# Rework of the dilated-group key layout and score computation in the second attention branch (`Turn.add`, new `k_sides`, `unit_b`)

A Trainium2 kernel in Tile, reviewed for correctness before it was run.

## The reference

~~~python
import jax, jax.numpy as jnp
from jax import lax
import numpy as np
D_MODEL = 1024
BATCH = 1
SEQ = 512
DEPTH = 1
HEAD_DIM = 64
ROT_DIM = HEAD_DIM // 4
ROPE_THETA = 500000.0
BLOCK = 128
A_Q_HEADS = 16
A_KV_HEADS = 4
A_WINDOW = 128
B_GROUPS = ((128, 1), (512, 4), (2048, 16))
B_NG = len(B_GROUPS)
B_HEADS_PER_GROUP = 4
B_HEADS = B_NG * B_HEADS_PER_GROUP
A_Q_W = A_Q_HEADS * HEAD_DIM
A_KV_W = A_KV_HEADS * HEAD_DIM
B_W = B_HEADS * HEAD_DIM
SPLITS = (A_Q_W, A_Q_W + A_KV_W, A_Q_W + 2 * A_KV_W, A_Q_W + 2 * A_KV_W + B_W, A_Q_W + 2 * A_KV_W + 2 * B_W)
IN_W = A_Q_W + 2 * A_KV_W + 3 * B_W
A_OUT_W = A_Q_W
B_OUT_W = B_HEADS_PER_GROUP * HEAD_DIM
N_BRANCH = 2
D_FF = ((8 * D_MODEL // 3 + 255) // 256) * 256
DN_ALPHA = (2 * DEPTH) ** 0.25
DN_BETA = (8 * DEPTH) ** -0.25
LN_EPS = 1e-5
NEG = -1e30
kernel_name = "hybrid_gated_window_dilated_encoder_layer"
def layer_norm(x, g, b):
    xf = x.astype(jnp.float32)
    mu = xf.mean(-1, keepdims=True)
    var = jnp.square(xf - mu).mean(-1, keepdims=True)
    return ((xf - mu) * lax.rsqrt(var + LN_EPS) * g.astype(jnp.float32) + b.astype(jnp.float32)).astype(x.dtype)
def rope_partial(t, pos):
    half = ROT_DIM // 2
    inv = ROPE_THETA ** (-jnp.arange(half, dtype=jnp.float32) / half)
    ang = pos.astype(jnp.float32)[:, None] * inv[None, :]
    cos = jnp.cos(ang)[None, :, None, :].astype(t.dtype)
    sin = jnp.sin(ang)[None, :, None, :].astype(t.dtype)
    t1, t2, tp = t[..., :half], t[..., half:ROT_DIM], t[..., ROT_DIM:]
    return jnp.concatenate([t1 * cos - t2 * sin, t1 * sin + t2 * cos, tp], axis=-1)
def windowed_gqa_sink(q, k, v, sink):
    b, s, hq, dh = q.shape
    hkv = k.shape[2]
    g = hq // hkv
    nb = s // BLOCK
    pad = ((0, 0), (BLOCK, BLOCK), (0, 0), (0, 0))
    kp = jnp.pad(k, pad)
    vp = jnp.pad(v, pad)
    qg = q.reshape(b, s, hkv, g, dh)
    sk = sink.astype(jnp.float32).reshape(1, hkv, g, 1)
    scale = dh ** -0.5
    def block(i):
        start = i * BLOCK
        qb = lax.dynamic_slice_in_dim(qg, start, BLOCK, axis=1)
        kb = lax.dynamic_slice_in_dim(kp, start, 3 * BLOCK, axis=1)
        vb = lax.dynamic_slice_in_dim(vp, start, 3 * BLOCK, axis=1)
        qpos = start + jnp.arange(BLOCK)
        kpos = start - BLOCK + jnp.arange(3 * BLOCK)
        valid = (jnp.abs(kpos[None, :] - qpos[:, None]) <= A_WINDOW) & ((kpos >= 0) & (kpos < s))[None, :]
        sc = jnp.einsum('bqkgd,bskd->bkgqs', qb, kb).astype(jnp.float32) * scale
        sc = jnp.where(valid, sc, NEG)
        m = jnp.maximum(sc.max(-1), sk)
        p = jnp.exp(sc - m[..., None])
        den = p.sum(-1) + jnp.exp(sk - m)
        o = jnp.einsum('bkgqs,bskd->bqkgd', p, vb.astype(jnp.float32))
        o = o / den.transpose(0, 3, 1, 2)[..., None]
        return o.reshape(b, BLOCK, hq * dh)
    out = lax.map(block, jnp.arange(nb))
    return out.transpose(1, 0, 2, 3).reshape(b, s, hq * dh)
def dilated_mixture(q, k, v):
    b, s, ng, hg, dh = q.shape
    nb = s // BLOCK
    scale = dh ** -0.5
    qs = [q[:, :, gi] for gi in range(ng)]
    ks = [k[:, :, gi] for gi in range(ng)]
    vs = [v[:, :, gi] for gi in range(ng)]
    def block(i):
        start = i * BLOCK
        qpos = start + jnp.arange(BLOCK)
        outs, maxs, dens = [], [], []
        for gi, (w, d) in enumerate(B_GROUPS):
            n_side = (w // 2) // d
            offs = jnp.arange(-n_side, n_side + 1) * d
            idx = qpos[:, None] + offs[None, :]
            valid = (idx >= 0) & (idx < s)
            idx_c = jnp.clip(idx, 0, s - 1)
            qb = lax.dynamic_slice_in_dim(qs[gi], start, BLOCK, axis=1)
            kb = jnp.take(ks[gi], idx_c, axis=1)
            vb = jnp.take(vs[gi], idx_c, axis=1)
            sc = jnp.einsum('bqhd,bqjhd->bhqj', qb, kb).astype(jnp.float32) * scale
            sc = jnp.where(valid[None, None], sc, NEG)
            m = sc.max(-1)
            p = jnp.exp(sc - m[..., None])
            l = p.sum(-1)
            o = jnp.einsum('bhqj,bqjhd->bqhd', p, vb.astype(jnp.float32)) / l.transpose(0, 2, 1)[..., None]
            outs.append(o)
            maxs.append(m)
            dens.append(l)
        m_all = jnp.stack(maxs)
        l_all = jnp.stack(dens)
        wts = l_all * jnp.exp(m_all - m_all.max(0, keepdims=True))
        wts = wts / wts.sum(0, keepdims=True)
        o = (wts.transpose(0, 1, 3, 2)[..., None] * jnp.stack(outs)).sum(0)
        return o.reshape(b, BLOCK, hg * dh)
    out = lax.map(block, jnp.arange(nb))
    return out.transpose(1, 0, 2, 3).reshape(b, s, hg * dh)
def setup_inputs(seed: int = 0) -> dict:
    key = jax.random.key(seed)
    ks = jax.random.split(key, 16)
    f32 = jnp.float32
    n = lambda k, shape, sc: jax.random.normal(k, shape, f32) * sc
    x = jax.random.normal(ks[0], (BATCH, SEQ, D_MODEL), f32)
    w_in = n(ks[1], (DEPTH, D_MODEL, IN_W), D_MODEL ** -0.5)
    col_scale = np.ones((IN_W,), np.float32)
    col_scale[SPLITS[1]:SPLITS[2]] = DN_BETA
    col_scale[SPLITS[4]:] = DN_BETA
    w_in = w_in * jnp.asarray(col_scale)
    a_sink = n(ks[2], (DEPTH, A_Q_HEADS), 0.5)
    w_gate = n(ks[3], (DEPTH, D_MODEL, N_BRANCH * D_MODEL), D_MODEL ** -0.5)
    b_gate = n(ks[4], (DEPTH, N_BRANCH * D_MODEL), 0.1)
    w_br_a = n(ks[5], (DEPTH, A_OUT_W, D_MODEL), A_OUT_W ** -0.5)
    w_br_b = n(ks[6], (DEPTH, B_OUT_W, D_MODEL), B_OUT_W ** -0.5)
    w_out = n(ks[7], (DEPTH, D_MODEL, D_MODEL), DN_BETA * D_MODEL ** -0.5)
    ln1_g = 1.0 + n(ks[8], (DEPTH, D_MODEL), 0.02)
    ln1_b = n(ks[9], (DEPTH, D_MODEL), 0.02)
    w_ff_gate = n(ks[10], (DEPTH, D_MODEL, D_FF), D_MODEL ** -0.5)
    w_ff_up = n(ks[11], (DEPTH, D_MODEL, D_FF), D_MODEL ** -0.5)
    w_ff_down = n(ks[12], (DEPTH, D_FF, D_MODEL), DN_BETA * D_FF ** -0.5)
    ln2_g = 1.0 + n(ks[13], (DEPTH, D_MODEL), 0.02)
    ln2_b = n(ks[14], (DEPTH, D_MODEL), 0.02)
    return {"x": x, "w_in": w_in, "a_sink": a_sink, "w_gate": w_gate, "b_gate": b_gate,
            "w_br_a": w_br_a, "w_br_b": w_br_b, "w_out": w_out, "ln1_g": ln1_g, "ln1_b": ln1_b,
            "w_ff_gate": w_ff_gate, "w_ff_up": w_ff_up, "w_ff_down": w_ff_down,
            "ln2_g": ln2_g, "ln2_b": ln2_b}
def reference(x, w_in, a_sink, w_gate, b_gate, w_br_a, w_br_b, w_out, ln1_g, ln1_b,
              w_ff_gate, w_ff_up, w_ff_down, ln2_g, ln2_b):
    b, s, _ = x.shape
    pos = jnp.arange(s)
    h = x
    for l in range(DEPTH):
        proj = h @ w_in[l]
        qa, ka, va, qb, kb, vb = jnp.split(proj, SPLITS, axis=-1)
        qa = rope_partial(qa.reshape(b, s, A_Q_HEADS, HEAD_DIM), pos)
        ka = rope_partial(ka.reshape(b, s, A_KV_HEADS, HEAD_DIM), pos)
        va = va.reshape(b, s, A_KV_HEADS, HEAD_DIM)
        qb = rope_partial(qb.reshape(b, s, B_HEADS, HEAD_DIM), pos).reshape(b, s, B_NG, B_HEADS_PER_GROUP, HEAD_DIM)
        kb = rope_partial(kb.reshape(b, s, B_HEADS, HEAD_DIM), pos).reshape(b, s, B_NG, B_HEADS_PER_GROUP, HEAD_DIM)
        vb = vb.reshape(b, s, B_NG, B_HEADS_PER_GROUP, HEAD_DIM)
        o_a = windowed_gqa_sink(qa, ka, va, a_sink[l]).astype(h.dtype)
        o_b = dilated_mixture(qb, kb, vb).astype(h.dtype)
        gates = jax.nn.sigmoid(h @ w_gate[l] + b_gate[l])
        g_a, g_b = jnp.split(gates, N_BRANCH, axis=-1)
        mixed = g_a * (o_a @ w_br_a[l]) + g_b * (o_b @ w_br_b[l])
        y = mixed @ w_out[l]
        h = layer_norm(DN_ALPHA * h + y, ln1_g[l], ln1_b[l])
        f = (jax.nn.silu(h @ w_ff_gate[l]) * (h @ w_ff_up[l])) @ w_ff_down[l]
        h = layer_norm(DN_ALPHA * h + f, ln2_g[l], ln2_b[l])
    return h
_drawn_inputs = setup_inputs
def setup_inputs(seed=0):
    import zlib
    import numpy as np
    out = dict(_drawn_inputs(seed))
    spreads = {}
    factors = {'a_sink': 28.054,
     'w_gate': 5.626,
     'b_gate': 33.163,
     'w_br_a': 2.975,
     'w_br_b': 3.147,
     'ln1_g': 2.879,
     'ln1_b': 2.736,
     'ln2_g': 7.546,
     'ln2_b': 7.888}
    for name, (base, spread) in spreads.items():
        noise = np.random.default_rng([zlib.crc32(name.encode()), seed]).standard_normal(out[name].shape)
        drawn = base * np.exp(spread * noise) if base else spread * noise
        out[name] = __import__('jax').numpy.asarray(drawn.astype(out[name].dtype))
    for name, factor in factors.items():
        out[name] = (out[name] * factor).astype(out[name].dtype)
    return out
~~~

## The kernel before

This version passed the check below.

Parts that the change does not touch are left out, as marked.

~~~python
import heapq
from collections import deque
from contextlib import ExitStack
import concourse.bass as bass
import concourse.tile as tile
from concourse import mybir
from concourse._compat import with_exitstack
F32 = mybir.dt.float32
F32R = mybir.dt.float32r
BF16 = mybir.dt.bfloat16
AF = mybir.ActivationFunctionType
ALU = mybir.AluOpType
P = 128
S = 512
D = 1024
KD = D // P
DFF = 2816
NFF = DFF // P
NR = 4
ALPHA = 2.0 ** 0.25
LN_EPS = 1e-5
BIG = 3.0e38
U_KA = 0
U_QA = U_KA + 2
U_VA = U_QA + 8
U_QKB = U_VA + 2
U_V0 = U_QKB + 12
U_VB = U_V0 + 2
U_GATE = U_VB + 4
U_BRA = U_GATE + 16
U_BRB = U_BRA + 8
U_OUT = U_BRB + 2
U_FF = U_OUT + 8
U_DOWN = U_FF + 2 * NFF
N_UNITS = U_DOWN + NFF
PE, ACT, DVE, POOL, SP = "PE", "ACT", "DVE", "POOL", "SP"
HOP, HOP_PE, SAME = 0.20, 0.33, 0.11
BIAS = 0.2
SPARE, SPARE2 = 18, 8
BRANCHES = "a0 a1 a2 b0 a3 b1 b2 a4 b3 b4 a5 b5 b6 a6 b7 a7"
N_BEGIN = 2
N_HALF = 3
N_LAST1, N_LAST = 5, 4
BANKS = dict(dense=3, s=2, tb=2, o=1, d=8)
UNITS = 2
SPIN = 4
CUTS = ((0, 128), (128, 256), (256, 512))
FIRST = {("k", 0): (-1000, -998.2, -997.2), ("q", 0): (-998.8, -998.1, -997.1), ("v", 0): (-998.7, -998, -997),
# ... lines 49 to 52 left out
STEPS = {6 * c + f: [(c, n) for n in ns] for c in range(3)
         for f, ns in ((6, (0, 1)), (7, (2,)), (8, (3,)), (9, (4,)), (10, (5,)), (11, (6,))) if 6 * c + f < 22}
STEPS[21] = [(2, 4), (2, 5), (2, 6)]
ORDER = """
# ... lines 57 to 70 left out
class Program:
# ... lines 72 to 137 left out
    def run(self):
# ... lines 139 to 143 left out
        dma = [0.0, 0.0]
        def add(o):
            heapq.heappush(times, o.ready)
            for e, _ in o.alts:
# ... lines 148 to 233 left out
    def stuck(self, pending):
        raise RuntimeError("no operation can go on: " + str(self.used) + str(
            {e: [(o.prio, [b.keys for b in o.bufs if b.tile is None]) for o in v[:6]]
             for e, v in pending.items()}))
def act(n, psum=False, extra=0):
    return (0.052 if psum else 0.094) + 0.000833 * n + 0.093 * extra
def dve(n, fast=False, extra=0.0):
    return 0.069 + (0.00074 if fast else 0.00104) * n + extra
def pe(n):
    return max(0.11, 0.0133 + n / 2400)
@with_exitstack
def hybrid_layer(ctx: ExitStack, tc: tile.TileContext, wpack, xT, xtok, sink, bgate,
# ... lines 246 to 248 left out
    slab = ctx.enter_context(tc.tile_pool(name="slab", bufs=1))
    dram = ctx.enter_context(tc.tile_pool(name="dram", bufs=1, space=bass.MemoryType.DRAM))
    psum = ctx.enter_context(tc.tile_pool(name="psum", bufs=8, space=bass.MemoryType.PSUM))
    N_SLOT = 85 - 2 * N_TWO
# ... lines 253 to 261 left out
    def slot(dt=F32, cls=None):
        cls = cls or "gen"
        return Buf("slot", cls, lambda: slab.tile([P, S], dt, tag="slab", bufs=N_SLOT, name=name("sl")))
    def bank(cls):
        return Buf("bank", cls, lambda: psum.tile([P, S], F32, tag="bank", bufs=8, name=name("ps")))
    def two(dt=F32R):
        return Buf("two", None, lambda: slab.tile([P, 2, S], dt, tag="two", bufs=N_TWO, name=name("tw")))
    def x4():
        return Buf("x4", None, lambda: slab.tile([P, 4, S], F32R, tag="x4", bufs=4, name=name("x4")))
    def stats():
        return Buf("st", None, lambda: slab.tile([P, 96], F32, tag="st", bufs=4, name=name("st")))
    def fixed(shape, nm):
        b = Buf("fixed", None, None)
        b.tile = slab.tile(shape, F32, tag=nm, bufs=1, name=nm)
        return b
    def copy(eng, dst, src):
        if eng == ACT:
            nc.scalar.activation(dst, src, AF.Copy)
# ... lines 280 to 295 left out
    LOOK, LOOK_E, LOOK_W, LOOK_U, LOOK_T = 130.0, 80.0, 30.0, 15.0, (-300.0, -118.0, -114.5, -108.0)
# ... lines 297 to 331 left out
    warm = slab.tile([P, S], BF16, tag="warm", bufs=1, name="warm")
    warmb = Buf("fixed", None, None)
    warmb.tile = warm
    op([(DVE, 0.3)], lambda e: nc.vector.memset(warm, 0.0), writes=[warmb], abs_prio=-2000)
    wps = bank("tb")
    def spin(e):
        for i in range(2):
            mm(wps.t, warm[:, :P], warm, start=True, stop=True)
    for i in range(SPIN):
        op([(PE, 0.86)], spin, reads=[warmb], writes=[wps], abs_prio=-2000 + i)
    xh4, xl4 = [x4(), x4()], [x4(), x4()]
    xh = [lambda k=k: xh4[k // 4].t[:, k % 4] for k in range(KD)]
# ... lines 344 to 350 left out
    for j in range(KD):
        st, ap = slot(F32, "xs"), FIRST["x"][j]
        load(st, xT[j], abs_prio=ap)
        th, tl = xtok_of(j)
        op(cp_alts(S), lambda e, j=j, st=st: copy(e, xh[j](), st.t), reads=[st], writes=[th], abs_prio=ap)
        op([(DVE, dve(S))], lambda e, j=j, st=st: nc.vector.tensor_tensor(
            xl[j](), st.t, f32(xh[j]()), op=ALU.subtract), reads=[st, th], writes=[tl], abs_prio=ap)
    cosT, sinT, mA, mB = slot(), slot(), slot(), slot()
    for t_, src, ap in ((cosT, ropec, -119.5), (sinT, ropes, -119.4)):
        for i in range(8):
            op([(POOL, 1.0)], lambda e, t_=t_, i=i, src=src: nc.gpsimd.dma_start(t_.t[16 * i:16 * i + 16], src[0:16]),
               writes=[(t_, i)], abs_prio=ap, moves=0.1)
    load(mA, maska, abs_prio=-119.3, dst=lambda: mA.t[:, :384])
# ... lines 364 to 369 left out
    def feat_k(ps, wu, k, mov, toks, nk=KD, col=None, n0=0, n1=S):
        j, c = col(k) if col else (k // 4, (k % 4) * P)
        wh, wl = wu[j]
        mh, ml = mov[0][k], mov[1][k]
        def go(e):
            a, b = wh.t[:, c:c + P], wl.t[:, c:c + P]
            x0, x1 = mh()[:, n0:n1], ml()[:, n0:n1]
            o = ps.t[:, n0:n1]
            mm(o, a, x0, start=(k == 0), stop=False)
            mm(o, a, x1, start=False, stop=False)
            mm(o, b, x0, start=False, stop=(k == nk - 1))
        op([(PE, 3 * pe(n1 - n0))], go, reads=[wtok(wh, c), wtok(wl, c), *toks(k)], writes=[ps])
        pr.T += 3 * pe(n1 - n0)
    XM = (xh, xl)
    def feat_x(ps, wu):
        for k in range(KD):
            feat_k(ps, wu, k, XM, xtok_of)
    EV, NOW = -100.0, -300.0
    SHUF = [*range(8, 16), *range(0, 8), *range(24, 32), *range(16, 24)]
    class Turn:
        def __init__(self):
            self.m, self.t = [], slot()
        def add(self, ps, post, *args):
            raw, n = slot(), len(self.m)
            op(cp_alts(S, True), lambda e: copy(e, raw.t, ps.t), reads=[ps], writes=[raw], prio=EV)
            for hh in range(2):
                op([(SP, 0.1)], lambda e, a=64 * hh, d=32 * n + 16 * hh: nc.sync.dma_start(
                    self.t.t[d:d + 16], raw.t[a:a + 16]), reads=[raw], writes=[(self.t, n, hh)], prio=EV)
            heads = [tuple(slot(F32R) for _ in range(1 + (post is k_post))) for _ in range(2)]
            self.m.append((raw, heads, post, args))
            return [post.head(h, hh, *args) for hh, h in enumerate(heads)]
        def turn(self):
            n = len(self.m)
            t, w = self.t, slot()
            r = slice(0, 32 * n)
            toks = [(t, i, hh) for i in range(n) for hh in range(2)]
            op([(DVE, dve(S, extra=0.03))], lambda e: nc.vector.stream_shuffle(w.t[r], t.t[r], SHUF), reads=toks,
               writes=[w], prio=EV)
            op([(DVE, dve(S))], lambda e: nc.vector.tensor_tensor(t.t[r], t.t[r], cosT.t[r], op=ALU.mult),
               reads=[*toks, *[(cosT, i) for i in range(8)]], writes=[t], prio=EV)
            op([(DVE, dve(S))], lambda e: nc.vector.tensor_tensor(w.t[r], w.t[r], sinT.t[r], op=ALU.mult),
               reads=[w, *[(sinT, i) for i in range(8)]], writes=[w], prio=EV)
            op([(DVE, dve(S))], lambda e: nc.vector.tensor_tensor(t.t[r], t.t[r], w.t[r], op=ALU.add),
               reads=[t, w], writes=[t], prio=EV)
            for i, (raw, heads, post, args) in enumerate(self.m):
                for hh in range(2):
                    op([(SP, 0.1)], lambda e, raw=raw, a=64 * hh, d=32 * i + 16 * hh: nc.sync.dma_start(
                        raw.t[a:a + 16], t.t[d:d + 16]), reads=[t, raw], writes=[(raw, hh)], prio=EV)
                post(raw, heads, *args)
    def view(ap, nt, src):
        if nt == 0:
            return ap
        if src:
            return ap.rearrange("p (r t i) -> p t r i", r=4, t=nt)
        return ap.rearrange("p (t r i) -> p t r i", r=4, t=nt)
    def q_post(R, heads, nt, kv_half):
        for hh in range(2):
            a = 64 * hh
            hr = 64 * kv_half[hh]
            lr = 64 - hr
            t, = heads[hh]
            op(cp64(), lambda e, t=t, a=a, hr=hr: copy(
                e, view(t.t[hr:hr + 64], nt, False), view(R.t[a:a + 64], nt, True)),
               reads=[R, (R, hh)], writes=[(t, "h"), (t, "room")], prio=EV)
            op([(DVE, dve(S, extra=0.11))], lambda e, t=t, a=a, hr=hr, lr=lr: nc.vector.tensor_tensor(
                view(t.t[lr:lr + 64], nt, False), view(R.t[a:a + 64], nt, True),
                view(f32(t.t[hr:hr + 64]), nt, False), op=ALU.subtract),
               reads=[R, (R, hh), (t, "h")], writes=[(t, "l")], prio=EV)
    q_post.head = lambda h, hh, nt, kv_half: (h[0], 64 * kv_half[hh])
    def k_post(R, heads, nt):
        for hh in range(2):
            a, c = 64 * hh, 64 - 64 * hh
            t, kl = heads[hh]
            for d, key in ((a, "h"), (c, "d")):
                op(cp64(), lambda e, t=t, a=a, d=d: copy(
                    e, view(t.t[d:d + 64], nt, False), view(R.t[a:a + 64], nt, True)),
                   reads=[R, (R, hh)], writes=[(t, key), (kl, "room" + key)], prio=EV)
            op([(DVE, dve(S, extra=0.11))], lambda e, t=t, kl=kl, a=a: nc.vector.tensor_tensor(
                view(kl.t[a:a + 64], nt, False), view(R.t[a:a + 64], nt, True),
                view(f32(t.t[a:a + 64]), nt, False), op=ALU.subtract),
               reads=[R, (R, hh), (t, "h")], writes=[(kl, "h")], prio=EV)
            op(cp64(), lambda e, kl=kl, a=a, c=c: copy(e, kl.t[c:c + 64], f32(kl.t[a:a + 64])),
               reads=[(kl, "h")], writes=[(kl, "d")], prio=EV)
    k_post.head = lambda h, hh, nt: h
    def scores(o_of, q, qc, k, kc, n):
        (qt, hr), (kt, kl) = q, k
        def go():
            o = o_of()
            mm(o, qt.t[:, qc:qc + P], kt.t[:, kc:kc + n], start=True, stop=False, skip_group_check=True)
            mm(o, qt.t[:, qc:qc + P], kl.t[:, kc:kc + n], start=False, stop=True, skip_group_check=True)
        return go, [(qt, "h"), (qt, "l"), (kt, "h"), (kt, "d"), (kl, "h"), (kl, "d")]
    def turned_values(u, nt, turn_by=0, done=None):
        src = []
        w = S // nt
        for i in range(2):
            ps = done
            if i or not done:
                ps = bank("dense")
                feat_x(ps, unit(u + i))
            t = slot()
            def evac(e, t=t, ps=ps):
                s = view(ps.t, nt, True)
                if turn_by:
                    copy(e, view(t.t[:, turn_by * w:], nt - turn_by, False), s[:, :nt - turn_by])
                    copy(e, view(t.t[:, :turn_by * w], turn_by, False), s[:, nt - turn_by:])
                else:
                    copy(e, view(t.t, nt, False), s)
            op(cp_alts(S, True), evac, reads=[ps], writes=[t], prio=EV)
            src.append(t)
        res = []
        for b in range(NR):
            pb = bank("tb")
            def turn(e, pb=pb, b=b):
                for i in range(2):
                    nc.tensor.transpose(pb.t[:, i * P:(i + 1) * P], src[i].t[:, b * P:(b + 1) * P], ident.t)
            op([(PE, 0.22)], turn, reads=[*src, ident], writes=[pb])
            res.append(value_split(pb))
        return res
    def value_split(pb, c0=0):
        t = slot(F32R)
        v = lambda: t.t.rearrange("p (h c) -> p h c", h=4)
        s = lambda: pb.t[:, c0:c0 + 256].rearrange("p (h c) -> p h c", h=4)
        op(cp_alts(256, True), lambda e: copy(e, v()[:, :, 0:64], s()), reads=[pb],
           writes=[(t, "h"), (t, "room")], prio=EV)
        op([(DVE, dve(256))], lambda e: nc.vector.tensor_tensor(
            v()[:, :, 64:128], s(), f32(v()[:, :, 0:64]), op=ALU.subtract),
           reads=[pb, (t, "h")], writes=[(t, "l")], prio=EV)
        return t
    def vtok(t):
        return [(t, "h"), (t, "l")]
    def token_values():
        parts_ = []
        for k in range(KD):
# ... lines 503 to 506 left out
            split(st, h, l, prio=-LOOK, hold=[(l, "room")])
            parts_.append((h, l))
        res = ([], [])
        for r in range(NR):
            ps = bank("dense")
            for k in range(KD):
                wh, wl = parts_[k]
                def go(e, ps=ps, k=k, wh=wh, wl=wl, r=r):
                    a, b = xh[k]()[:, r * P:(r + 1) * P], xl[k]()[:, r * P:(r + 1) * P]
                    mm(ps.t, a, wh.t, start=(k == 0), stop=False)
                    mm(ps.t, a, wl.t, start=False, stop=False)
                    mm(ps.t, b, wh.t, start=False, stop=(k == KD - 1))
# ... lines 519 to 524 left out
    def normalise(p_of, tok, n, f_of, ftok):
        def go(e):
            if e == ACT:
                nc.scalar.activation(p_of(), p_of(), AF.Copy, scale=f_of())
# ... lines 529 to 531 left out
    def turned_probs(srcs, toks):
        pb = bank("tb")
        def go(e):
            for i, s in enumerate(srcs):
                nc.tensor.transpose(pb.t[:, i * P:(i + 1) * P], s(), ident.t)
        op([(PE, 0.37)], go, reads=[*toks, ident], writes=[pb])
        h, l = slot(F32R, "att"), slot(F32R, "att")
        op(cp_alts(S, True), lambda e: copy(e, h.t, pb.t), reads=[pb], writes=[h, (l, "room")])
        op([(DVE, dve(S))], lambda e: nc.vector.tensor_tensor(l.t, pb.t, f32(h.t), op=ALU.subtract),
           reads=[pb, h], writes=[l])
        return h, l
    oa2 = [two(F32) for _ in range(4)]
    obT = [slot(F32, "res") for _ in range(2)]
    def unit_a(g, b, qs, kk, vs):
# ... lines 546 to 548 left out
        U = Buf("unit", None, lambda: True)
        st = stats()
        ps_ = []
        for h in range(4):
            sb, p = bank("s"), slot(F32, "att")
            ps_.append(p)
            go, toks = scores(lambda sb=sb: sb.t[:, :n], qs[h], b * P, kk, kbs[0] * P, n)
            op([(PE, 2 * pe(n))], lambda e, go=go: go(), reads=toks + ([(U, 0)] if h else []),
               writes=[sb] + ([] if h else [(U, 0)]))
            c = 4 * g + h
            op([(POOL, 0.13)], lambda e, p=p, c=c: nc.gpsimd.tensor_copy(p.t[:, n:n + 1], nsink.t[:, c:c + 1]),
               reads=[nsink, (U, 0)], writes=[(p, "s")])
            op([(DVE, dve(n, extra=0.06))], lambda e, p=p, sb=sb, c=c, h=h: nc.vector.tensor_tensor_reduce(
                out=p.t[:, :n], in0=sb.t[:, :n], in1=mA.t[:, m0:m0 + n], scale=-0.125,
                scalar=nsink.t[:, c:c + 1], op0=ALU.add, op1=ALU.min, accum_out=st.t[:, h:h + 1]),
               reads=[sb, mA, nsink, (p, "s")], writes=[p, (st, "m", h)])
            exps.append(op([(ACT, act(n + 1, extra=2))], lambda e, p=p, h=h: nc.scalar.activation(
                p.t[:, :n + 1], p.t[:, :n + 1], AF.Exp, bias=st.t[:, h:h + 1], scale=-1.0,
                accum_out=st.t[:, 4 + h:5 + h]), reads=[p, (st, "m", h)], writes=[p, (st, "l", h)]))
        op([(DVE, 0.12)], lambda e: nc.vector.reciprocal(st.t[:, 8:12], st.t[:, 4:8]),
           reads=[(st, "l", h) for h in range(4)], writes=[(st, "r")])
        for h in range(4):
            normalise(lambda h=h: ps_[h].t[:, :n], ps_[h], n, lambda h=h: st.t[:, 8 + h:9 + h], (st, "r"))
        o = bank("o")
        for j, kb in enumerate(kbs):
            hh, ll = turned_probs([lambda h=h, j=j: ps_[h].t[:, j * P:(j + 1) * P] for h in range(4)], ps_)
            def pv(e, j=j, kb=kb, hh=hh, ll=ll):
                v = vs[kb].t.rearrange("p (h c) -> p h c", h=4)[:, g, :]
                mm(o.t, v, hh.t, start=(j == 0), stop=False)
                mm(o.t, v, ll.t, start=False, stop=(j == len(kbs) - 1))
            op([(PE, 2 * pe(S))], pv, reads=[hh, ll, *vtok(vs[kb])], writes=[o])
        t = slot(F32, "att")
        op(cp_alts(S, True), lambda e: copy(e, t.t[0:64], o.t[64:128]), reads=[o], writes=[t])
        def add(e):
            for a in range(2):
                dst = oa2[g].t[64 * a:64 * a + 64].rearrange("p m (r t i) -> p m r t i", r=4, t=4)[:, :, :, b]
                x, y = [v[0:64].rearrange("p (m a r i) -> p m a r i", m=2, a=2, r=4)[:, :, a] for v in (o.t, t.t)]
                nc.vector.tensor_tensor(dst, x, y, op=ALU.add)
        lasts.append(op([(DVE, 0.67)], add, reads=[o, t, (U, 0)], writes=[(oa2[g], b)]))
    def unit_b(hs, q, k, v0, v1, v2):
        U = Buf("unit", None, lambda: True)
        st = stats()
        pn = [slot(F32, "att"), slot(F32, "att")]
        pd = [slot(F32, "att"), slot(F32, "att")]
        win = [(64, 256), (0, 256), (0, 256), (0, 192)]
        def zero(e):
            nc.gpsimd.memset(pn[0].t[:, 0:64], 0.0)
            nc.gpsimd.memset(pn[1].t[:, 448:512], 0.0)
        op([(POOL, 0.3)], zero, reads=[(q[2][0], "l"), (k[2][1], "d")], writes=[(pn[0], "z"), (pn[1], "z"), (U, 0)])
        for half in range(2):
            sb = bank("s")
            gos, toks = [], []
            for b in (2 * half, 2 * half + 1):
                w0, w1 = win[b]
                c = (b % 2) * 256
                go, tk = scores(lambda sb=sb, c=c, w0=w0, w1=w1: sb.t[:, c + w0:c + w1],
                                q[0], b * P, k[0], b * P - 64 + w0, w1 - w0)
                gos.append(go)
                toks += tk
            op([(PE, 4 * pe(256))], lambda e, gos=gos: [g() for g in gos], reads=toks + [(U, 0)], writes=[sb])
            for b in (2 * half, 2 * half + 1):
                w0, w1 = win[b]
                c = (b % 2) * 256
                op([(DVE, dve(256, extra=0.06))], lambda e, sb=sb, b=b, c=c, w0=w0, w1=w1, half=half:
                   nc.vector.tensor_tensor_reduce(
                       out=pn[half].t[:, c + w0:c + w1], in0=sb.t[:, c + w0:c + w1], in1=mB.t[:, w0:w1],
                       scale=-0.125, scalar=BIG, op0=ALU.add, op1=ALU.min, accum_out=st.t[:, b:b + 1]),
                   reads=[sb, mB, (pn[half], "z")], writes=[(pn[half], b), (st, "m", b)])
                exps.append(op([(ACT, act(256, extra=2))], lambda e, b=b, c=c, w0=w0, w1=w1, half=half:
                            nc.scalar.activation(
                                pn[half].t[:, c + w0:c + w1], pn[half].t[:, c + w0:c + w1], AF.Exp,
                                bias=st.t[:, b:b + 1], scale=-1.0, accum_out=st.t[:, 16 + b:17 + b]),
                    reads=[(pn[half], b), (st, "m", b)], writes=[(pn[half], b), (st, "l", b)]))
        for half in range(2):
            sb = bank("s")
            gos, toks = [], []
            for r in (2 * half, 2 * half + 1):
                for g in (1, 2):
                    c = (r % 2) * 256 + (g - 1) * P
                    go, tk = scores(lambda sb=sb, c=c: sb.t[:, c:c + P], q[g], r * P, k[g], r * P, P)
                    gos.append(go)
                    toks += tk
            op([(PE, 8 * pe(P))], lambda e, gos=gos: [g() for g in gos], reads=toks + [(U, 0)], writes=[sb])
            for r in (2 * half, 2 * half + 1):
                c = (r % 2) * 256
                op([(DVE, dve(256, extra=0.06))], lambda e, sb=sb, r=r, c=c, half=half:
                   nc.vector.tensor_tensor_reduce(
                       out=pd[half].t[:, c:c + 256], in0=sb.t[:, c:c + 256], in1=mB.t[:, 256:512],
                       scale=-0.125, scalar=BIG, op0=ALU.add, op1=ALU.min, accum_out=st.t[:, 4 + r:5 + r]),
                   reads=[sb, mB], writes=[(pd[half], r), (st, "m", 4 + r)])
                exps.append(op([(ACT, act(256, extra=2))], lambda e, r=r, c=c, half=half: nc.scalar.activation(
                    pd[half].t[:, c:c + 256], pd[half].t[:, c:c + 256], AF.Exp, bias=st.t[:, 4 + r:5 + r],
                    scale=-1.0, accum_out=st.t[:, 20 + r:21 + r]),
                    reads=[(pd[half], r), (st, "m", 4 + r)], writes=[(pd[half], r), (st, "l", 4 + r)]))
        for r in range(NR):
            def cross(e, r=r):
                for b in range(NR):
                    x, y = slice(32 * b, 32 * b + 32), slice(32 * r, 32 * r + 32)
                    nc.gpsimd.tensor_copy(st.t[x, 12 + r:29 + r:16], st.t[y, b:17 + b:16])
                    nc.gpsimd.tensor_copy(st.t[y, 8 + b:25 + b:16], st.t[x, 4 + r:21 + r:16])
            op([(POOL, 2.07)], cross, reads=[(st, w, i) for w in "ml" for i in range(8)],
               writes=[(st, "x", r)])
        def merge1(e):
            t = st.t
            nc.vector.tensor_tensor(t[:, 32:40], t[:, 0:8], t[:, 8:16], op=ALU.min)
            nc.vector.tensor_tensor(t[:, 40:48], t[:, 32:40], t[:, 0:8], op=ALU.subtract)
            nc.vector.tensor_tensor(t[:, 48:56], t[:, 32:40], t[:, 8:16], op=ALU.subtract)
        def merge2(e):
            t = st.t
            nc.vector.tensor_tensor(t[:, 56:72], t[:, 40:56], t[:, 16:32], op=ALU.mult)
            nc.vector.tensor_tensor(t[:, 72:80], t[:, 56:64], t[:, 64:72], op=ALU.add)
            nc.vector.reciprocal(t[:, 80:88], t[:, 72:80])
            nc.vector.tensor_tensor(t[:, 88:96], t[:, 40:48], t[:, 80:88], op=ALU.mult)
        op([(DVE, 0.5)], merge1, reads=[(st, "x", r) for r in range(NR)], writes=[(st, "d")])
        exps.append(op([(ACT, 0.12)], lambda e: nc.scalar.activation(st.t[:, 40:56], st.t[:, 40:56], AF.Exp),
                       reads=[(st, "d")], writes=[(st, "d")]))
        op([(DVE, 0.74)], merge2, reads=[(st, "d")], writes=[(st, "f")])
        for b in range(NR):
            half, c = b // 2, (b % 2) * 256
            w0, w1 = win[b]
            normalise(lambda half=half, c=c, w0=w0, w1=w1: pn[half].t[:, c + w0:c + w1], (pn[half], b), 256,
                      lambda b=b: st.t[:, 88 + b:89 + b], (st, "f"))
        for r in range(NR):
            half, c = r // 2, (r % 2) * 256
            normalise(lambda half=half, c=c: pd[half].t[:, c:c + 256], (pd[half], r), 256,
                      lambda r=r: st.t[:, 92 + r:93 + r], (st, "f"))
        o = bank("o")
        for g, vs in ((1, v1), (2, v2)):
            hh, ll = turned_probs(
                [lambda r=r, g=g: pd[r // 2].t[:, (r % 2) * 256 + (g - 1) * P:(r % 2) * 256 + g * P]
                 for r in range(NR)], [(pd[r // 2], r) for r in range(NR)])
            def pv(e, g=g, vs=vs, hh=hh, ll=ll):
                for r in range(NR):
                    v = vs[r].t.rearrange("p (h c) -> p h c", h=4)[:, hs, :]
                    c = slice(r * P, (r + 1) * P)
                    mm(o.t[:, c], v, hh.t[:, c], start=(g == 1 and r == 0), stop=False, skip_group_check=True)
                    mm(o.t[:, c], v, ll.t[:, c], start=False, stop=False, skip_group_check=True)
            op([(PE, 8 * pe(P))], pv, reads=[hh, ll] + [x for t in vs for x in vtok(t)], writes=[o])
        def window(b, low):
            half, c = b // 2, (b % 2) * 256 + (0 if low else P)
            return lambda: pn[half].t[:, c:c + P]
        for ms in ((1, 2), (3, 0)):
            srcs, toks = [], []
            for m in ms:
                prs = [(m - 1, False), (m, True)] if m else [(0, True), (3, False)]
                for b, low in prs:
                    srcs.append(window(b, low))
                    toks += [(pn[b // 2], b), (pn[b // 2], "z")]
            hh, ll = turned_probs(srcs, toks)
            def pv(e, ms=ms, hh=hh, ll=ll):
                for n, m in enumerate(ms):
                    v = v0[m].t.rearrange("p (h c) -> p h c", h=4)[:, hs, :]
                    dst = o.t.rearrange("p (r b i) -> p r b i", r=4, b=4)
                    dst = dst[:, :, m - 1:m + 1] if m else dst[:, :, 0:4:3]
                    for part in (hh, ll):
                        src = part.t[:, n * 256:(n + 1) * 256].rearrange("p (b r i) -> p r b i", b=2, r=4)
                        mm(dst, v, src, start=False, stop=(m == 0 and part is ll), skip_group_check=True)
            op([(PE, 4 * pe(256))], pv, reads=[hh, ll] + [x for m in ms for x in vtok(v0[m])], writes=[o])
        t = slot(F32, "att")
        op(cp_alts(S, True), lambda e: copy(e, t.t[0:64], o.t[64:128]), reads=[o], writes=[t])
        a = 64 * (hs % 2)
        lasts.append(op([(DVE, dve(S))], lambda e: nc.vector.tensor_tensor(
            obT[hs // 2].t[a:a + 64], o.t[0:64], t.t[0:64], op=ALU.add),
            reads=[o, t, (U, 0)], writes=[(obT[hs // 2], hs % 2)]))
    gz = {}
    away = {}
    def gate(f, put=False):
        ps = bank("dense")
        feat_x(ps, unit(U_GATE + f))
        t = slot()
        gz[f] = t
        op([(ACT, act(S, True, 1))], lambda e: nc.scalar.activation(t.t, ps.t, AF.Identity, bias=bg.t[:, f:f + 1]),
           reads=[ps, bg], writes=[t], prio=EV)
        if put:
            d = Buf("dram", None, lambda: dram.tile([P, S], F32, name=name("gz")))
            op([(SP, 0.73)], lambda e: nc.sync.dma_start(d.t, t.t), reads=[t], writes=[d], prio=EV)
            away[f] = d
    def dense(u, *post):
        ps = bank("dense")
        feat_x(ps, unit(u))
        return env["turn"].add(ps, *post)
    psk, psq, psv = bank("dense"), bank("dense"), bank("dense")
    for k in range(KD):
        for w, ps in (("k", psk), ("q", psq), ("v", psv)):
            feat_k(ps, [first[w, 0], first[w, 1]], k, XM, xtok_of)
    env = {"gate": 0, "qs": {}, "ks": {}, "turn": Turn()}
    ka = env["turn"].add(psk, k_post, 4)
    qa = env["turn"].add(psq, q_post, 4, (0, 0))
    load(mB, maskb, prio=0)
    def step(w):
        if w == "T":
            env["turn"].turn()
            env["turn"] = Turn()
        elif w == "VA":
            env["va"] = turned_values(U_VA, 4, 0, psv)
        elif w[0] == "q":
            i = int(w[1])
            kv = (i // 2) % 2
            qa.extend(dense(U_QA + i, q_post, 4, (kv, kv)))
        elif w == "k1":
            ka.extend(dense(U_KA + 1, k_post, 4))
        elif w[0] == "A":
            g = int(w[1])
            for b in range(NR):
                unit_a(g, b, qa[4 * g:4 * g + 4], ka[g], env["va"])
        elif w[0] in "gG":
            for _ in range(int(w[1:] or 1)):
                gate(env["gate"], w[0] == "G")
                env["gate"] += 1
        elif w[0] in "QK":
            pair, g = int(w[1]), int(w[2])
            u = U_QKB + 6 * pair + 2 * g + (w[0] == "K")
            if w[0] == "Q":
                env["qs"][pair, g] = dense(u, q_post, 4 if g == 0 else 0, (0, 1))
            else:
                env["ks"][pair, g] = dense(u, k_post, 8 if g == 0 else 0)
        elif w == "V0":
            env["v0"] = turned_values(U_V0, 8, 1)
        elif w == "V":
            env["v1"], env["v2"] = token_values()
        elif w[0] == "B":
            hs = int(w[1])
            unit_b(hs, [env["qs"][hs // 2, g][hs % 2] for g in range(3)],
                   [env["ks"][hs // 2, g][hs % 2] for g in range(3)], env["v0"], env["v1"], env["v2"])
    for w in ORDER.split():
        step(w)
    def free_all(e):
        pr.limits.update(gen=N_SLOT - N_WS2 - N_WHL, ws=N_WS2, whl=N_WHL1)
        pr.spare = SPARE2
    op([(POOL, 0.0)], free_all, after=lasts)
    def split_of(src, toks, prio=0.0):
        h, l = slot(F32R), slot(F32R)
        src = src if callable(src) else lambda b=src: b.t
        op(cp_alts(S), lambda e: copy(e, h.t, src()), reads=toks, writes=[h, (l, "room")], prio=prio)
        op([(DVE, dve(S))], lambda e: nc.vector.tensor_tensor(l.t, src(), f32(h.t), op=ALU.subtract),
           reads=[*toks, h], writes=[l], prio=prio)
        return h, l
    def moving(parts):
        return ([lambda p=p: p[0].t for p in parts], [lambda p=p: p[1].t for p in parts])
    for f, d in away.items():
# ... lines 789 to 791 left out
    for f in range(16):
        op([(ACT, act(S))], lambda e, f=f: nc.scalar.activation(gz[f].t, gz[f].t, AF.Sigmoid),
           reads=[gz[f]], writes=[gz[f]], after=exps)
    sa = [split_of(lambda t=t, m=m: t.t[:, m], [(t, b) for b in range(NR)], -20) for t in oa2 for m in range(2)]
    MA = moving(sa)
# ... lines 797 to 799 left out
    def branch(w):
        f = int(w[1])
        ps = bank("dense")
        if w[0] == "a":
            wu = unit(U_BRA + f)
# ... lines 805 to 807 left out
        else:
# ... lines 809 to 812 left out
            g, o = gz[8 + f], gz[f]
        m = op([(DVE, dve(S))], lambda e: nc.vector.tensor_tensor(g.t, g.t, ps.t, op=ALU.mult),
               reads=[g, ps], writes=[g], prio=EV)
        if f in half:
            op([(DVE, dve(S))], lambda e: nc.vector.tensor_tensor(g.t, g.t, o.t, op=ALU.add),
               reads=[g, o], writes=[g], prio=EV)
            sm[f] = split_of(g, [g], EV)
        half.add(f)
        return m
    half = set()
    words = BRANCHES.split()
    for i, w in enumerate(words):
        if "b" in w and not wb:
            sb_ = [split_of(t, [(t, 0), (t, 1)], -20) for t in obT]
            MB = moving(sb_)
# ... lines 828 to 842 left out
    def tok_major(nk, last, us_of, u0, g, b, finish, fine, alpha=ALPHA):
        acc = {(t, j): bank("d") for t in range(NR) for j in range(2)}
        def kmm(k, t, j, c0, c1, us, wu):
            wh, wl = wu[j]
            ps = acc[t, j]
            def go(e):
                a0, a1 = us[0].t[:, t * P:(t + 1) * P], us[1].t[:, t * P:(t + 1) * P]
                o = ps.t[:, c0:c1]
# ... lines 851 to 902 left out
        pr.urgent = False
    def copy_by_act(dst, src, n, ps, reads, writes, prio=EV):
        op([(ACT, act(n, ps))], lambda e: copy(ACT, dst(), src()), reads=reads, writes=writes, prio=prio)
    h1h4, h1l4 = [x4(), x4()], [x4(), x4()]
    h1f = {(j, n): [slot(), slot()] for j in range(2) for n in range(2)}
    def turn_h1(t, j, c0, c1, tok):
        pb = bank("tb")
        z = xt[t, j]
        def go(e):
            for kk in range(4):
                nc.tensor.transpose(pb.t[:, kk * P:(kk + 1) * P], z.t[:, kk * P:(kk + 1) * P], ident.t)
# ... lines 914 to 936 left out
    HP = S // 2
    LO, HI = slice(0, HP), slice(HP, S)
    su, uf = {}, {}
    silus = {}
    def tt(dst, x, y, o, reads, writes, w=HP, prio=EV):
        op([(DVE, dve(w))], lambda e: nc.vector.tensor_tensor(dst(), x(), y(), op=o), reads=reads, writes=writes,
           prio=prio)
    def parts(h, l, src, reads, n, prio, whole=True):
        copy_by_act(h[0], src, n, False, reads, [h[1], l[2]], prio)
        tt(l[0], src, lambda: f32(h[0]()), ALU.subtract, [*reads, h[1]], [l[1]], n, prio)
    def hl(st, prio):
        h, l = slot(F32R, "whl"), slot(F32R, "whl")
        parts((lambda: h.t, h), (lambda: l.t, l, (l, "room")), lambda: st.t, [st], S, prio)
        return h, l
    TP = {}
# ... lines 952 to 998 left out
    class Quad:
# ... lines 1000 to 1023 left out
        def product(self, s, b, ps, tok, c, first):
            h, l = self.A[s]
            bh, bl, toks = tokens_of(b)
            def go(e, ks=range(4)):
                o = ps.t[:, c]
                for k in ks:
# ... lines 1030 to 1068 left out
    class Chunk:
        STEPS = (("A12", "B21", "x", True, [(0, 0)]), ("A11", "B11", "y", True, [(0, 0)]),
# ... lines 1071 to 1076 left out
        def fetch(self, i, r, j):
            st = Buf("slot", ("gen", "wf"), lambda: slab.tile([P, S], F32, tag="slab", bufs=N_SLOT, name=name("wf")))
# ... lines 1079 to 1130 left out
        def step(self, n):
# ... lines 1132 to 1134 left out
            for a in range(2):
# ... lines 1136 to 1138 left out
                for m in range(N_PAIR):
                    (ah, al, toks), w = forms[m], wh[m]
                    def go(e, ps=ps, ah=ah, al=al, w=w, a=a, m=m):
                        x0, x1 = ah()[:, a * P:(a + 1) * P], al()[:, a * P:(a + 1) * P]
                        mm(ps.t, x0, w[0].t, start=(first and m == 0), stop=False, skip_group_check=True)
# ... lines 1144 to 1158 left out
    STAGES = (("A11", "A12"), ("S1",), ("S2",), ("S3",), ("S4",), ("A22",))
    H = N_HALF
# ... lines 1161 to 1251 left out
def kernel(x, w_in, a_sink, w_gate, b_gate, w_br_a, w_br_b, w_out, ln1_g, ln1_b,
# ... lines 1253 to 1273 left out
    for name, v in feeds.items():
        v = np.ascontiguousarray(v)
        arrays[name] = v
        args.append(nc.dram_tensor(name, v.shape, mybir.dt.from_np(v.dtype), kind="ExternalInput").ap())
    out = nc.dram_tensor("out", (4, 128, 1024), F32, kind="ExternalOutput").ap()
# ... lines 1279 to 1284 left out
~~~

## The change

For the two dilated groups, each key head is stored with its high and low parts side by side, in blocks of 128 columns. One moving operand of 256 columns then covers both parts, so four matmuls of 128 columns per residue become two of 256. The high-part and low-part scores land in separate halves of a PSUM bank. The vector engine adds them: first the high half plus the mask, then the low half inside the existing reduce. Slot counts stay as they were, and group 0 keeps the old layout.

~~~diff
--- before.py
+++ after.py
@@ -394,9 +394,9 @@
             op(cp_alts(S, True), lambda e: copy(e, raw.t, ps.t), reads=[ps], writes=[raw], prio=EV)
             for hh in range(2):
                 op([(SP, 0.1)], lambda e, a=64 * hh, d=32 * n + 16 * hh: nc.sync.dma_start(
                     self.t.t[d:d + 16], raw.t[a:a + 16]), reads=[raw], writes=[(self.t, n, hh)], prio=EV)
-            heads = [tuple(slot(F32R) for _ in range(1 + (post is k_post))) for _ in range(2)]
+            heads = [tuple(slot(F32R) for _ in range(2 - (post is q_post))) for _ in range(2)]
             self.m.append((raw, heads, post, args))
             return [post.head(h, hh, *args) for hh, h in enumerate(heads)]
         def turn(self):
             n = len(self.m)
@@ -450,8 +450,23 @@
                reads=[R, (R, hh), (t, "h")], writes=[(kl, "h")], prio=EV)
             op(cp64(), lambda e, kl=kl, a=a, c=c: copy(e, kl.t[c:c + 64], f32(kl.t[a:a + 64])),
                reads=[(kl, "h")], writes=[(kl, "d")], prio=EV)
     k_post.head = lambda h, hh, nt: h
+    def k_sides(R, heads):
+        for hh in range(2):
+            a, c = 64 * hh, 64 - 64 * hh
+            for i, t in enumerate(heads[hh]):
+                src = lambda i=i, a=a: R.t[a:a + 64, 256 * i:256 * i + 256].rearrange("p (r c) -> p r c", r=2)
+                at = lambda d, x, t=t: t.t[d:d + 64].rearrange("p (r x c) -> p r x c", r=2, x=2)[:, :, x]
+                for d, key in ((a, "h"), (c, "d")):
+                    op([(ACT, act(256, extra=1.3)), (DVE, 0.26)], lambda e, d=d, src=src, at=at: copy(e, at(d, 0), src()),
+                       reads=[R, (R, hh)], writes=[(t, key)], prio=EV)
+                op([(DVE, dve(256, extra=0.08))], lambda e, src=src, at=at, a=a: nc.vector.tensor_tensor(
+                    at(a, 1), src(), f32(at(a, 0)), op=ALU.subtract), reads=[R, (R, hh), (t, "h")],
+                   writes=[(t, "l")], prio=EV)
+                op([(ACT, act(256, extra=1.3)), (DVE, 0.26)], lambda e, at=at, a=a, c=c: copy(
+                    e, at(c, 1), f32(at(a, 1))), reads=[(t, "l")], writes=[(t, "m")], prio=EV)
+    k_sides.head = lambda h, hh: h
     def scores(o_of, q, qc, k, kc, n):
         (qt, hr), (kt, kl) = q, k
         def go():
             o = o_of()
@@ -593,9 +608,9 @@
         win = [(64, 256), (0, 256), (0, 256), (0, 192)]
         def zero(e):
             nc.gpsimd.memset(pn[0].t[:, 0:64], 0.0)
             nc.gpsimd.memset(pn[1].t[:, 448:512], 0.0)
-        op([(POOL, 0.3)], zero, reads=[(q[2][0], "l"), (k[2][1], "d")], writes=[(pn[0], "z"), (pn[1], "z"), (U, 0)])
+        op([(POOL, 0.3)], zero, reads=[(q[2][0], "l"), (k[2][1], "m")], writes=[(pn[0], "z"), (pn[1], "z"), (U, 0)])
         for half in range(2):
             sb = bank("s")
             gos, toks = [], []
             for b in (2 * half, 2 * half + 1):
@@ -619,24 +634,27 @@
                                 pn[half].t[:, c + w0:c + w1], pn[half].t[:, c + w0:c + w1], AF.Exp,
                                 bias=st.t[:, b:b + 1], scale=-1.0, accum_out=st.t[:, 16 + b:17 + b]),
                     reads=[(pn[half], b), (st, "m", b)], writes=[(pn[half], b), (st, "l", b)]))
         for half in range(2):
-            sb = bank("s")
-            gos, toks = [], []
-            for r in (2 * half, 2 * half + 1):
-                for g in (1, 2):
-                    c = (r % 2) * 256 + (g - 1) * P
-                    go, tk = scores(lambda sb=sb, c=c: sb.t[:, c:c + P], q[g], r * P, k[g], r * P, P)
-                    gos.append(go)
-                    toks += tk
-            op([(PE, 8 * pe(P))], lambda e, gos=gos: [g() for g in gos], reads=toks + [(U, 0)], writes=[sb])
             for r in (2 * half, 2 * half + 1):
                 c = (r % 2) * 256
+                sb = bank("s")
+                def go(e, sb=sb, r=r, c=c):
+                    for g in (1, 2):
+                        mm(sb.t.rearrange("p (x g c) -> p x g c", x=2, g=2)[:, :, g - 1],
+                           q[g][0].t[:, r * P:(r + 1) * P],
+                           k[g][r // 2].t[:, c:c + 256].rearrange("p (x c) -> p x c", x=2),
+                           start=True, stop=True, skip_group_check=True)
+                toks = [(q[g][0], w) for g in (1, 2) for w in "hl"] + [(k[g][r // 2], w) for g in (1, 2) for w in "hdlm"]
+                op([(PE, 2 * pe(256))], go, reads=toks + [(U, 0)], writes=[sb])
+                op([(DVE, dve(256))], lambda e, sb=sb, c=c, half=half: nc.vector.tensor_tensor(
+                    pd[half].t[:, c:c + 256], sb.t[:, 0:256], mB.t[:, 256:512], op=ALU.add), reads=[sb, mB],
+                   writes=[(pd[half], r)])
                 op([(DVE, dve(256, extra=0.06))], lambda e, sb=sb, r=r, c=c, half=half:
                    nc.vector.tensor_tensor_reduce(
-                       out=pd[half].t[:, c:c + 256], in0=sb.t[:, c:c + 256], in1=mB.t[:, 256:512],
+                       out=pd[half].t[:, c:c + 256], in0=sb.t[:, 256:512], in1=pd[half].t[:, c:c + 256],
                        scale=-0.125, scalar=BIG, op0=ALU.add, op1=ALU.min, accum_out=st.t[:, 4 + r:5 + r]),
-                   reads=[sb, mB], writes=[(pd[half], r), (st, "m", 4 + r)])
+                   reads=[sb, (pd[half], r)], writes=[(pd[half], r), (st, "m", 4 + r)])
                 exps.append(op([(ACT, act(256, extra=2))], lambda e, r=r, c=c, half=half: nc.scalar.activation(
                     pd[half].t[:, c:c + 256], pd[half].t[:, c:c + 256], AF.Exp, bias=st.t[:, 4 + r:5 + r],
                     scale=-1.0, accum_out=st.t[:, 20 + r:21 + r]),
                     reads=[(pd[half], r), (st, "m", 4 + r)], writes=[(pd[half], r), (st, "l", 4 + r)]))
@@ -760,9 +778,9 @@
             u = U_QKB + 6 * pair + 2 * g + (w[0] == "K")
             if w[0] == "Q":
                 env["qs"][pair, g] = dense(u, q_post, 4 if g == 0 else 0, (0, 1))
             else:
-                env["ks"][pair, g] = dense(u, k_post, 8 if g == 0 else 0)
+                env["ks"][pair, g] = dense(u, k_sides) if g else dense(u, k_post, 8)
         elif w == "V0":
             env["v0"] = turned_values(U_V0, 8, 1)
         elif w == "V":
             env["v1"], env["v2"] = token_values()
~~~

## The check

The check is the build for the chip, then a run in the instruction-level simulator with its race detector on. The run must end, and the outputs must be finite and agree with the reference within bounds. The ways it can end:

A. it passes
B. a data race: two accesses to the same memory (SBUF, PSUM or DRAM) that nothing orders, a PSUM bank conflict among them
C. a semaphore race: a wait that different increments can meet, or an increment or clear that is not ordered with a wait and can change what the wait sees
D. deadlock or hang: instructions wait on each other for ever, whether the build finds the cycle, the simulator stops, or the run times out
E. NaN or inf turns up in an output or on the way
F. wrong values: finite, but they differ from the reference by more than the check allows
G. a read of memory that was never written or still holds another tile's data, or an access out of bounds
H. the build refuses the kernel: no space, an operand or instruction that the hardware rules do not allow, or a check of the builder such as low-precision accumulation
I. the chip stops the program with an error

## The review, before the run

**Key layout.** `k_sides` fills two tiles per head. Tile `i` takes source columns `256*i..256*i+255` as `(r c)` with `r=2`. It writes them through `"p (r x c) -> p r x c"`, so block `r` holds 128 high columns and then 128 low columns. The reader uses `k[g][r // 2].t[:, c:c + 256]` with `c = (r % 2) * 256`. For r=3 that is tile 1, columns 256..511, holding source columns 384..511. The old code read `r * P = 384`, so the indices agree. `nt` was 0 for these groups, so no token permutation is lost.

**Coverage.** Keys "h" and "d" fill x=0 on partition halves `a` and `c`. Keys "l" and "m" fill x=1 on the same halves. All 128 partitions by 512 columns are written. The matmul waits for all of `"hdlm"` on the tile it reads and for `"hl"` of q. `zero` now waits on `(k[2][1], "m")`, a token that `k_sides` does write on tile 1.

**Arithmetic.** The q tile holds its high part on one half and its low part on the other; the key part is duplicated on both. x=0 gives (q_h+q_l)·k_h and x=1 gives (q_h+q_l)·k_l. Their sum is the old two-matmul chain.

**PSUM.** The output view `(x g c)` indexed at `g - 1` writes columns `x*256 + (g-1)*128`. The two matmuls therefore fill all 512 columns: 0..255 are high scores for g=1,2 and 256..511 are low scores. The second `start=True` falls in the same bank. By the Trainium skill's page on PSUM, such a start clears written-bits but not data, and the g=1 result is already complete. The old code also issued several starts per bank.

**Vector ops.** Each takes one PSUM operand and one SBUF operand, within the one-PSUM-input limit. The first `tensor_tensor` writes `pd[half].t[:, c:c + 256]` in full. The reduce then reads the same bytes as `in1` and overwrites them at identical addresses. Token `(pd[half], r)` orders add, reduce and Exp, and Tile orders the real accesses. `scale=-0.125` multiplies (low + (high + mask)), as before. The mask is added once and stays finite.

**Partition rules.** The subtract in `k_sides` reads `R.t[a:a+64]` and `at(a, 0)`, both starting at partition `a`, so no two SBUF inputs start in different quadrants. The copies from half `a` to half `c` have a single input, as in `k_post`.

**Dtypes and shapes.** The key tiles are F32R, rounded on write and read back through `f32`. Source and target are both `[64, 2, 128]`. Matmul output and moving operand are both `[128, 2, 128]`. The `pv` matmuls already use more dimensions than that.

**Closures.** `src`, `at`, `d`, `a`, `c`, `sb`, `r` and `half` are bound as defaults wherever they vary. `k_sides.head` takes no extra argument, and `dense(u, k_sides)` passes none.

**Slots and banks.** `2 - (post is q_post)` gives 1 for q and 2 for both key forms, so the demand is unchanged. Class "s" allows two banks. A unit now asks for 2+4 of them rather than 2+2, one after another. Each is freed after its own reduces, which need no later bank, so a bank never waits for a later bank. Dropping the "room" token makes the two key tiles allocate separately while `raw` is held. The old code already allowed this kind of waiting between the two heads of one `raw`.

**Least trust.** The list scheduler in `Program.run` deserves the least. The new costs shift its whole order, and a tight "gen" or "att" limit could reach `stuck`. Nothing shown adds a circular wait, because the slot counts are equal and each bank has a short life.

Chances: A 88%, B 1%, C 1%, D 4%, E 1%, F 2%, G 1%, H 2%, I 0%.

Forecast: A.

## The result

The version passed the check.

## An earlier try

An earlier version of this change gave wrong values:

~~~text
output 0 (1, 512, 1024): relative error 4.804e-02 (under 2e-2 is asked for); farthest at (0, 18, 592): 6.135955810546875 for 3.6537535190582275
~~~

From that version to this one:

~~~diff
--- before.py
+++ after.py
@@ -449,19 +449,19 @@
                 view(f32(t.t[a:a + 64]), nt, False), op=ALU.subtract),
                reads=[R, (R, hh), (t, "h")], writes=[(kl, "h")], prio=EV)
             op(cp64(), lambda e, kl=kl, a=a, c=c: copy(e, kl.t[c:c + 64], f32(kl.t[a:a + 64])),
                reads=[(kl, "h")], writes=[(kl, "d")], prio=EV)
     k_post.head = lambda h, hh, nt: h
     def k_sides(R, heads):
         for hh in range(2):
             a, c = 64 * hh, 64 - 64 * hh
             for i, t in enumerate(heads[hh]):
-                src = lambda i=i: R.t[a:a + 64, 256 * i:256 * i + 256].rearrange("p (r c) -> p r c", r=2)
+                src = lambda i=i, a=a: R.t[a:a + 64, 256 * i:256 * i + 256].rearrange("p (r c) -> p r c", r=2)
                 at = lambda d, x, t=t: t.t[d:d + 64].rearrange("p (r x c) -> p r x c", r=2, x=2)[:, :, x]
                 for d, key in ((a, "h"), (c, "d")):
                     op([(ACT, act(256, extra=1.3)), (DVE, 0.26)], lambda e, d=d, src=src, at=at: copy(e, at(d, 0), src()),
                        reads=[R, (R, hh)], writes=[(t, key)], prio=EV)
                 op([(DVE, dve(256, extra=0.08))], lambda e, src=src, at=at, a=a: nc.vector.tensor_tensor(
                     at(a, 1), src(), f32(at(a, 0)), op=ALU.subtract), reads=[R, (R, hh), (t, "h")],
                    writes=[(t, "l")], prio=EV)
                 op([(ACT, act(256, extra=1.3)), (DVE, 0.26)], lambda e, at=at, a=a, c=c: copy(
                     e, at(c, 1), f32(at(a, 1))), reads=[(t, "l")], writes=[(t, "m")], prio=EV)
~~~

## Which parts matter

Each of these was run through the same check:

- the change without its part at lines 398 to 398 (from `heads = [tuple(slot(F32R) for _ in range(1 + (post is k_post))) for _ `) of the kernel before: was refused by the build ("IndexError: tuple index out of range /   line 1298, in kernel: hybrid_layer(tc, *args, out) /   line 792, in hybrid_layer: step(w)")
- the change without its part at lines 623 to 638 (from `sb = bank("s")`) of the kernel before: gave wrong values ("output 0 (1, 512, 1024): relative error 8.081e-02 (under 2e-2 is asked for); farthest at (0, 244, 867): -7.271901607513428 for 1.6935607194900513")

## Why

**Late binding in `k_sides`.** This is the place where the earlier try differs. The function passes lambdas to `op`, and they run after the loop over `hh` has moved on. The passing line is `src = lambda i=i, a=a: R.t[a:a + 64, 256 * i:256 * i + 256]...`. The earlier try differs from it only by the missing `a=a`, and it gave wrong values with relative error 4.804e-02.

Without the default, `src` reads `a` from the enclosing call, where the loop leaves it at 64. For `hh = 0`, the destination rows were still right, because `d=d` and the later `a=a` were bound. The source was rows 64 to 127, which belong to the other head of the pair. The high copy and the low subtraction used the same wrong rows, so the tile held the wrong head's key. They wait for `(R, 0)` and not for `(R, 1)`, so whether that head's rotated rows were already back is not shown. That explains a finite error with no complaint about memory.

By this reading, the first head of each pair was wrong in groups 1 and 2 and right in group 0, which still uses `k_post`. Which heads were wrong was not printed.

**Tile count.** `range(2 - (post is q_post))` gives one tile per head to `q_post` and two to both key forms. With the old `1 + (post is k_post)`, `k_sides` gets one tile per head. It enumerates whatever it is given, so it does not fail itself. The build stopped with "IndexError: tuple index out of range" under `step(w)`. The first index of 1 into such a tuple, in the code shown, is `(k[2][1], "m")` in the reads of `zero`.

**Layout and reader must agree.** Tile `i` holds two residues, each as 128 high columns followed by 128 low ones. The reader takes `k[g][r // 2].t[:, c:c + 256]` with `c = (r % 2) * 256`: residue 3 is tile 1, columns 256 to 511.

Keeping the old score code on the new tiles gave relative error 8.081e-02. `scores` unpacks `(kt, kl)` and reads column `r * P` of both tiles. For residue 0 it would add the high part of residue 0 to that of residue 2. For residue 1 it would read the low parts of residues 0 and 2.

**PSUM.** The view `(x g c)` puts high scores of both groups in columns 0 to 255 and low scores in 256 to 511. Both matmuls have `start=True, stop=True`, and nothing accumulates across them. The second start therefore has no open sum to lose; the Trainium skill's page on PSUM says a start clears status bits, not data. The banks asked for rise from two to four per unit in this part. The build found no deadlock and the race detector no conflict.

**Adding the two halves.** The first vector instruction writes high plus mask into `pd[half].t[:, c:c + 256]`. The reduce takes that as `in1` and writes the same bytes. The token `(pd[half], r)` is written by the add, read and written by the reduce, and read and written by the Exp.

The form needs `scale=-0.125` to cover the sum of both inputs. If it covered `in0` alone, the high scores would enter unscaled and with the wrong sign. The definition of the instruction is not printed; the agreement with the reference supports the needed reading.

**Not settled.** Whether `zero` needs "m" rather than "d" is not run; "d" is also a token `k_sides` writes. Dropping the "room" tokens is not run separately either. The scheduler's body is left out, so the pass shows that this order works and not how much room is left. No run above shows a time gained.

## On a chip

The pass leaves open the speed and the exact arithmetic on silicon: nothing shown measures the float32r products on a chip, and the skill page on ScalarE reports an `exp` error of up to 165 ULP, measured there for inputs in [1, 2). By the code, both SBUF inputs of each subtraction in `k_sides` start at partition `a`, so the cross-quadrant pair that the VectorE page ties to hangs does not arise from this change.

## The review in hindsight

The forecast was right. The deciding steps were the index check of `k[g][r // 2].t[:, c:c + 256]` against the `"p (r x c) -> p r x c"` layout, the count from `2 - (post is q_post)`, and the line "bound as defaults wherever they vary". The earlier try and the two runs with a part left out touch exactly these three places.

Some weaknesses remain. The closure check was right and is the one an earlier version would have failed, yet it got one sentence. It did not say that `src` without `a=a` would read rows 64 to 127 for both heads. Least trust went to the scheduler, whose body is left out; no run shows a failure there.

The review also wrote that "`scale=-0.125` multiplies (low + (high + mask)), as before". Before, `in1` was only the mask; now it carries the high scores as well, so the rule for what the scale covers matters for them too. That rule was assumed and not taken from a printed line. The result agrees with it.

## What to carry to other kernels

Where a builder stores lambdas and runs them later, list each loop variable that every lambda reads, nested helpers included, and check that it is bound; one missing `a=a` here gave another head's data with finite values. When a tile's layout changes, work an index from each block through writer and reader together, because the old reader on the new layout built, ran and gave wrong numbers. When a new variant joins an old one, check every test of identity such as `post is k_post` that sizes its buffers.
